# A change to a kernel

A Trainium2 kernel in Tile. Each change is traced through the code before it is run; then its result is given, and at the end why.

## The inputs

From the reference program:

~~~python
D_MODEL = 2048
BATCH = 1
SEQ = 256
DEPTH = 1
CHUNK = 64
Q_BLOCK = 128
EPS = 1e-6
ROPE_THETA = 10000.0
RET_HEADS = 8
RET_QK_DIM = 128
RET_V_DIM = 256
RET_QK_W = RET_HEADS * RET_QK_DIM
RET_V_W = RET_HEADS * RET_V_DIM
MLA_HEADS = 16
Q_LORA = 512
KV_LORA = 512
QK_NOPE = 128
QK_ROPE = 64
V_HEAD = 128
MLA_QK_DIM = QK_NOPE + QK_ROPE
MLA_V_W = MLA_HEADS * V_HEAD
D_FF = 4 * D_MODEL
IN_SPLITS = (RET_QK_W, RET_QK_W, RET_V_W, RET_V_W, Q_LORA, KV_LORA, QK_ROPE, D_MODEL, D_MODEL)
N_IN = sum(IN_SPLITS)
kernel_name = "hybrid_retention_mla_gated_encoder"
_drawn_inputs = setup_inputs
def setup_inputs(seed: int = 0) -> dict:
    key = jax.random.key(seed)
    ks = jax.random.split(key, 20)
    f32 = jnp.float32
    def nrm(k, shape, fan_in):
        return jax.random.normal(k, shape, f32) * (fan_in ** -0.5)
    def gain(k, shape):
        return 1.0 + 0.02 * jax.random.normal(k, shape, f32)
    x = jax.random.normal(ks[0], (BATCH, SEQ, D_MODEL), f32)
    start = jax.random.randint(ks[1], (BATCH, 1), 0, 4096, dtype=jnp.int32)
    positions = (start + jnp.arange(SEQ, dtype=jnp.int32)[None, :]).astype(jnp.int32)
    return {
        "x": x,
        "positions": positions,
        "norm_mix_g": gain(ks[2], (DEPTH, D_MODEL)),
        "w_in": nrm(ks[3], (DEPTH, D_MODEL, N_IN), D_MODEL),
        "ret_norm_g": gain(ks[4], (DEPTH, RET_V_W)),
        "w_ret_o": nrm(ks[5], (DEPTH, RET_V_W, D_MODEL), RET_V_W),
        "q_a_norm_g": gain(ks[6], (DEPTH, Q_LORA)),
        "w_q_b": nrm(ks[7], (DEPTH, Q_LORA, MLA_HEADS * MLA_QK_DIM), Q_LORA),
        "kv_a_norm_g": gain(ks[8], (DEPTH, KV_LORA)),
        "w_kv_b": nrm(ks[9], (DEPTH, KV_LORA, MLA_HEADS * (QK_NOPE + V_HEAD)), KV_LORA),
        "w_mla_o": nrm(ks[10], (DEPTH, MLA_V_W, D_MODEL), MLA_V_W),
        "w_out": nrm(ks[11], (DEPTH, D_MODEL, D_MODEL), D_MODEL),
        "norm_mlp_g": gain(ks[12], (DEPTH, D_MODEL)),
        "w_up": nrm(ks[13], (DEPTH, D_MODEL, D_FF), D_MODEL),
        "w_down": nrm(ks[14], (DEPTH, D_FF, D_MODEL), D_FF),
        "norm_f_g": gain(ks[15], (D_MODEL,)),
    }
def setup_inputs(seed=0):
    import zlib
    import numpy as np
    out = dict(_drawn_inputs(seed))
    spreads = {}
    factors = {'norm_mix_g': 3.887,
     'ret_norm_g': 22.912,
     'q_a_norm_g': 24.533,
     'kv_a_norm_g': 26.908,
     'norm_mlp_g': 12.366,
     'norm_f_g': 20.905}
    for name, (base, spread) in spreads.items():
        noise = np.random.default_rng([zlib.crc32(name.encode()), seed]).standard_normal(out[name].shape)
        drawn = base * np.exp(spread * noise) if base else spread * noise
        out[name] = __import__('jax').numpy.asarray(drawn.astype(out[name].dtype))
    for name, factor in factors.items():
        out[name] = (out[name] * factor).astype(out[name].dtype)
    return out
~~~

## The kernel

This version passes the check below. Parts that the changes do not touch are left out, as marked.

~~~python
import itertools
import math
from contextlib import ExitStack
import numpy as np
import concourse.bass as bass
import concourse.bacc as bacc
import concourse.tile as tile
from concourse import mybir
from concourse._compat import with_exitstack
from concourse.bass_utils import run_bass_kernel_spmd
F32 = mybir.dt.float32
F32R = mybir.dt.float32r
BF16 = mybir.dt.bfloat16
I32 = mybir.dt.int32
AF = mybir.ActivationFunctionType
ALU = mybir.AluOpType
P = 128
S = 256
D = 2048
KT = D // P
LORA = 512
LT = LORA // P
RH = 8
MH = 16
CHUNK = 64
DFF = 8192
FT = DFF // P
SU = 3
SJ = KT // 2
ST = SU * 1024 // P
EARLY, LATE = 6, 2
AHEAD = 4
PAIRED = 6
MAKE = 9, 2 * EARLY + 18
SUMS = (4, 7, 10), (0, 1, 2)
MANUAL = {getattr(mybir.EngineType, n) for n in ('Activation', 'DVE', 'PE', 'SP', 'Pool')}
SSF = 68
DP = FT // 2
KP = KT // 2
XC = 2, 10
# ... lines 41 to 46 stand in the diff
FETCH = 3, 6, 10, 13, 16
KEPT = 3
MORE = 3
EPS = 1e-6
QK_SCALE = float(192.0 ** -0.5)
LOWEST = -3.4e38
WARM = 8
MASKED = -3.0e38
MAGIC = 12582912.0
INV_2PI = float(np.float32(1.0 / (2.0 * math.pi)))
C1 = 6.25
C2 = 17.0 / 512.0
C3 = float(np.float32(2.0 * math.pi - C1 - C2))
PI_F = 3.1415925
V_MIX, V_RET, V_QA, V_KV, V_MLP, V_INV = 0, 16, 32, 36, 40, 56
N_VEC = 60
FIRSTS = 6
XN = (9, 13)
ANGLES = (0,) * 6 + (2,) * 8 + (0, 0)
FILL = 1, 1, 1, 1, 1, 1, 1, 1
LEAD = S + FIRSTS * P
C_ID, C_MASK = 0, 128
N_CONST = 512
def _consts():
    c = np.zeros((P, N_CONST), np.float32)
    c[:, C_ID : C_ID + P] = np.eye(P)
    p = np.arange(P)
    own = np.where(p[None, :] // CHUNK <= p[:, None] // CHUNK, 0.0, MASKED)
    c[:, C_MASK : C_MASK + 128] = own
    c[:, C_MASK + 256 : C_MASK + 384] = own
    return c
def _rope_cols():
    c = np.zeros((P, 4), np.float32)
    p = np.arange(P)
    inv64 = (10000.0 ** (-np.arange(64, dtype=np.float64) / 64)).astype(np.float32)
    inv32 = (10000.0 ** (-np.arange(32, dtype=np.float64) / 32)).astype(np.float32)
    c[:, 0] = np.tile(inv64, 2)
    c[:, 1] = np.tile(inv32, 4)
    c[:, 2] = np.where(p < 64, 1.0, -1.0)
    c[:, 3] = np.where(p % 64 < 32, 1.0, -1.0)
    return c
def _decay():
    lg = np.log(1.0 - 2.0 ** (-5.0 - np.arange(RH)))[None, :, None, None]
    m = np.arange(P)[:, None, None, None]
    n = np.arange(P)[None, None, None, :]
    diag = np.where(
        n // CHUNK < m // CHUNK, 0.0, np.exp(lg * np.abs(n - m))
    )
    diag = np.where(n // CHUNK > m // CHUNK, np.exp(lg * (n - m)), diag)
    off = np.exp(lg * (n + P - m))
    d = np.concatenate([diag, off], axis=2) * 128.0 ** -0.5
    return np.ascontiguousarray(d.reshape(P, RH, 256).astype(np.float32))
@with_exitstack
def block_kernel(ctx: ExitStack, tc: tile.TileContext, A):
    nc = tc.nc
    V, SC, G, PE = nc.vector, nc.scalar, nc.gpsimd, nc.tensor
    act = ctx.enter_context(tc.tile_pool(name="act", bufs=6))
    wp = ctx.enter_context(tc.tile_pool(name="wp", bufs=3))
    cp = ctx.enter_context(tc.tile_pool(name="cp", bufs=1))
    pmm = ctx.enter_context(tc.tile_pool(name="pmm", bufs=4, space=bass.MemoryType.PSUM))
    pat = ctx.enter_context(tc.tile_pool(name="pat", bufs=4, space=bass.MemoryType.PSUM))
    def big(name, dt=F32, shape=(P, KT, S)):
        return act.tile(list(shape), dt, tag="act16", name=name)
    class Pair:
        def __init__(self, name):
            self.t = [big(f"{name}{i}", F32R, (P, KT // 2, 2, S)) for i in range(2)]
        def both(self, k):
            return self.t[k // 8][:, k % 8].rearrange("p j n -> p (j n)")
        def hi(self, k, sl=slice(None)):
            return self.t[k // 8][:, k % 8, 0, sl]
        def lo(self, k, sl=slice(None)):
            return self.t[k // 8][:, k % 8, 1, sl]
        def span(self, k, n):
            b = self.t[k // 8][:, k % 8 : k % 8 + n]
            return b[:, :, 0], b[:, :, 1]
    class Lora:
        def __init__(self, t):
            self.t = t
        def both(self, k):
            return self.t[:, k].rearrange("p j n -> p (j n)")
# ... lines 127 to 130 left out
    def mmps(name):
        return pmm.tile([P, 512], F32, tag="mm", name=name)
    def atps(name):
        return pat.tile([P, 512], F32, tag="at", name=name)
# ... lines 135 to 137 left out
        dt, bufs = (F32, 5) if kind == "raw" else (F32R, 4)
        return wp.tile(shape, dt, tag=kind, bufs=bufs, name=f"{kind}{uid[0]}")
    def weights(src, shape, into=None):
        raw = wtile("raw", shape)
# ... lines 142 to 159 left out
    def t_unit(out, src, x):
        ws = [weights(src[:, half * HK : (half + 1) * HK], [P, HK, P]) for half in range(2)]
        for half, w in enumerate(ws):
            t_pass1(out, w, x, half * HK, HK, half == 0)
        for half, w in enumerate(ws):
            t_pass2(out, w, x, half * HK, HK, half == 1)
    def lora_pair(src, x, spare=False):
        hi, lo = weights(src, [P, 2, LT, P])
        for i in range(2):
            ps = (atps if spare and i else mmps)(f"lt{uid[0]}{i}")
# ... lines 170 to 174 left out
    def n_unit(outs, src, x, k0, nk, start, stop):
        for kh in range(0, nk, 2):
            w = weights(src[:, kh : kh + 2], [P, 2, 512])
            first, last = start and kh == 0, stop and kh == nk - 2
            for t, out in enumerate(outs):
# ... lines 180 to 188 left out
    def combine(pair, j, o, pool=None):
        n = o.shape[1]
        if pool:
            x, q = (
                pool.tile([P, n, 2, 2, P], F32, tag=f"mix{i}", bufs=1, name=f"mix{i}{uid[0]}_{j}") for i in range(2)
            )
            q = q.rearrange("p j k t n -> p j (k t) n")
        else:
            x, q = wtile("raw", [P, n, 2, 2, P]), wtile("raw", [P, n, 4, P])
        hi, lo = pair.span(2 * j, 2 * n)
        V.tensor_tensor(
            out=x.rearrange("p j k t n -> p (j k) (t n)"), in0=hi.bitcast(F32), in1=lo.bitcast(F32), op=ALU.add
        )
        a11, a12, a21, a22 = (x[:, :, k, t] for t in range(2) for k in range(2))
        a2, a5, a6, a4 = (q[:, :, f] for f in range(4))
        yield
        V.tensor_tensor(out=a2, in0=a11, in1=a12, op=ALU.subtract)
        V.tensor_tensor(out=a5, in0=a11, in1=a21, op=ALU.subtract)
        yield
        V.tensor_tensor(out=a6, in0=a2, in1=a21, op=ALU.subtract)
        V.tensor_tensor(out=a4, in0=a6, in1=a22, op=ALU.add)
        yield
        split(o[:, :, 0], o[:, :, 1], q)
    class Combos:
# ... lines 213 to 216 left out
        def make(self, c):
            if c % 2 == 0:
                self.t.append(big(f"{self.name}{c // 2}", F32R, (P, KT // 4, 2, 4, P)))
            return combine(self.pair, 2 * c, self.t[-1][:, c % 2 * 2 : c % 2 * 2 + 2])
# ... lines 221 to 227 left out
    slot = [0]
    env = {}
    def rings(pool, more, sraw, forms, big=None):
        slot[0] = -1
        env.update(pool=pool, more=more, sraw=sraw, forms=forms, big=big)
    def pair(shape):
# ... lines 234 to 237 left out
        if env["big"]:
            t = env["big"][:, slot[0] % (4 + more) - 4]
            n = math.prod(shape[1:])
            return [t[:, i, :n].rearrange("p (a b) -> p a b", a=shape[1]) for i in range(2)]
        return [
            pool.tile(shape, F32R, tag=f"more{kind}", bufs=more, name=f"more{kind}{uid[0]}_{slot[0]}")
            for kind in ("hi", "lo")
        ]
    class Step:
# ... lines 247 to 252 left out
            self.rb = wtile("raw", [P, 2, 512])
# ... lines 254 to 256 left out
                self.ra = wtile("raw", [P, 2, 512])
# ... lines 258 to 274 left out
        def middle(self):
            pass
        def mm(self, part):
            if part == 0 and self.j == 0:
                self.qs.update({f: (mmps if f in (3, 4, 2, 5) else atps)(f"zs{uid[0]}{f}") for f in (3, 4, 2, 5, 6, 1, 7)})
# ... lines 280 to 293 left out
    class Banks:
        def __init__(self, name, half, pairs, steps):
            self.name, self.half, self.q, self.rest = name, half, {}, {}
            self.left = {f: steps for f in range(1, 8)}
            self.left[0] = 0
            for f in ROLE.values():
                self.left[f] += 2 * (pairs - steps)
        def add(self, f, a, w):
            if f not in self.q:
                self.q[f] = (mmps if (f in ROLE.values()) == (self.half == 0) else atps)(f"{self.name}{self.half}{f}")
                start = True
            else:
                start = False
            self.left[f] -= 1
            q, (ah, al), (wh, wl) = self.q[f], a, w
            PE.matmul(q, ah, wh, start=start, stop=False)
            PE.matmul(q, ah, wl, start=False, stop=False)
            PE.matmul(q, al, wh, start=False, stop=self.left[f] == 0)
    class Tokens:
# ... lines 313 to 315 left out
        def load(self):
            pass
# ... lines 318 to 326 left out
    class Eight:
# ... lines 328 to 332 left out
            self.raw[part] = wtile("raw", [P, 2, 512])
            nc.sync.dma_start(self.raw[part], self.src[:, 1:3] if part else self.src[:, 0::3])
        def prep(self, part):
            if part == 0:
                self.h.prep()
            if self.into:
                if part == 0:
                    self.over = big(f"over{uid[0]}", F32R, (P, 2, 2, 2, 512))
# ... lines 341 to 355 left out
        def after(self, part):
            pass
# ... lines 358 to 400 left out
    def stream(parts, after):
        loaded = prepped = 0
        for n, (it, h) in enumerate(parts):
# ... lines 404 to 413 left out
    def product(parts, name, src, x, sets, tmp, at, done, order):
        count = sum(isinstance(p, Seven) for p, h in parts if h == 0)
        for half in range(len(at)):
            banks = Banks(name, half, KP, len(at[half]))
            def end(banks=banks, half=half):
                sums = partial(banks, tmp)
                late = max(at[half]) > KP - 3
                later.extend([d if late else 2 * d + 1, lambda: next(sums)] for d in range(2))
            def last(part, banks=banks, half=half):
                if part:
                    for t in range(2):
                        for c in range(2):
                            later.append([2 * t + c, lambda t=t, c=c: done(banks, t, c, 2 * half + c)])
            s = list(range(len(sets)))[: len(at[half])]
            n = [j for j in order if j not in s]
            for m in range(KP):
                if m in at[half]:
                    j = s.pop(0)
                    st = Seven(banks, src[half, j], Tokens(x, j, sets), count, end if m == max(at[half]) else None)
# ... lines 433 to 500 left out
    x = Pair("x")
# ... lines 502 to 507 left out
    firsts = [(mmps if j < 4 else atps)(f"first{j}") for j in range(FIRSTS)]
# ... lines 509 to 511 left out
    def angles():
        V.tensor_copy(posf, posi)
        yield
        for j, (ang, kk) in enumerate(turned):
            V.tensor_scalar(ang, posf, vec[:, V_INV + j : V_INV + j + 1], None, op0=ALU.mult)
            yield
            for _ in range(2):
# ... lines 519 to 529 left out
    with tc.manual_schedule(engines=MANUAL):
        rows, turning = [], angles()
        def fetch(k):
            t = lead0[:, N_VEC:] if k == 0 else wtile("raw", [P, LEAD])
# ... lines 534 to 538 left out
            rows.append(t)
# ... lines 540 to 543 left out
        for _ in range(WARM):
            PE.matmul(spin, cold[:, :P], cold, start=True, stop=True)
        for k in range(KT):
# ... lines 547 to 571 left out
            for _ in range(ANGLES[k]):
                next(turning, None)
    for _ in turning:
        pass
# ... lines 576 to 592 left out
    def table(j):
# ... lines 594 to 604 left out
        tabs.append((cos, sin))
# ... lines 606 to 621 left out
    qk = big("qk", shape=(P, 2, RH, S))
    class Turned:
# ... lines 624 to 626 left out
            self.raw[part] = wtile("raw", [P, HK, P])
# ... lines 628 to 632 left out
        def mm(self, part):
# ... lines 634 to 638 left out
            if part:
# ... lines 640 to 643 left out
                if i:
                    later.append([1, lambda: rope(qk[:, :, h], vals.pop(h), *tabs[0], 64)])
    vals = {}
    rv = big("rv", shape=(P, 2, D))
    def tokens(out, act):
        def done(banks, t, c, col):
            o = out[:, t, col * 512 : (col + 1) * 512]
            V.tensor_tensor(out=o, in0=banks.q[ROLE[t, c]], in1=banks.rest[t, c], op=ALU.add)
            later.append([1, lambda: SC.activation(o, o, act, scale=rx[:, t : t + 1])])
        return done
    def run(parts, after=lambda n: None):
# ... lines 655 to 658 left out
    def room(name, more, sraw, big=None):
# ... lines 660 to 662 left out
        rings(pool, more, sraw, pool.tile([P, 2, 2, 512], F32, name=f"{name}forms"), big)
        return ctx, pool, tmp
    spare = big("sparea", F32R, (P, 2, 2, 1024))
    sums = big("sumsa", shape=(P, 8, 512))
# ... lines 667 to 670 left out
    product(parts, "rv", A["w_rv"], x, xs, tmp, SEVEN["rv"], tokens(rv, AF.Copy), range(KP))
# ... lines 672 to 674 left out
    def gates(banks, t, c, col):
# ... lines 676 to 679 left out
        later.append([1, lambda: SC.activation(o, o, AF.Silu, scale=rx[:, t : t + 1])])
    product(parts, "rg", A["w_rg_s"], x, xs, tmp, SEVEN["rg"], gates, range(KP))
    making = iter([])
    def after(n):
# ... lines 684 to 688 left out
        if n in XC:
            i = 2 * XC.index(n)
            making = combine(x, i, xc[:, i : min(i + 2, 3)], ip)
        next(making, None)
# ... lines 693 to 696 left out
    ry = Pair("ry")
    def n_cols(name, src, x, c, between=()):
        pss = [mmps(f"{name}{c}{t}") for t in range(2)]
        todo = iter(between)
        for kq in range(4):
            n_unit(pss, src[4 * c + kq], x, 4 * kq, 4, kq == 0, kq == 3)
            fn = next(todo, None)
# ... lines 704 to 707 left out
    def lora_norm(s, parts):
# ... lines 709 to 714 left out
        for i, (t, c0, ps) in enumerate(parts):
# ... lines 716 to 744 left out
    def compress():
        for t in range(2):
            pkv.append([mmps(f"kv{t}"), mmps(f"kw{t}")])
# ... lines 748 to 760 left out
    def queries():
        pcq.extend(atps(f"cq{t}") for t in range(2))
        for k in range(0, KT, 2):
# ... lines 764 to 766 left out
            if k == 2:
                for _ in key_turn():
                    pass
            else:
                next(making, None)
# ... lines 772 to 781 left out
    if True:
        preps, sds, ons = {}, {}, {}
        def ret_gates():
            for g in range(2, RH // 2):
                pss = [mmps(f"rg{g}{t}") for t in range(2)]
# ... lines 787 to 807 left out
        def ret_scores(h):
            q, k = qk[:, 0, h], qk[:, 1, h]
            qs, ks, _, dec = preps[h]
# ... lines 811 to 828 left out
            on = rp.tile([P, 2, S], F32, tag="on", bufs=3, name=f"on{h}")
# ... lines 830 to 858 left out
        gates = itertools.chain(ret_gates(), kvs)
        for h in range(RH):
            next(gates, None)
# ... lines 862 to 866 left out
            for _ in range(FILL[h]):
                next(gates, None)
            ret_values(h)
        next(kvs)
        next(kvs)
        ret_out(RH - 2)
        next(kvs)
        next(kvs)
        ret_out(RH - 1)
        spare = big("spare", F32R, (P, 2, 2, 1024))
        m1 = big("m1", shape=(P, 2, D))
    for _ in range(4):
        next(kvs)
# ... lines 880 to 883 left out
    making = itertools.chain(combine(x, 3, xd, kp), *(combine(ry, j, yc[:, j : j + 1], kp) for j in range(yc.shape[1])))
    for _ in kvs:
        pass
# ... lines 887 to 891 left out
    for _ in making:
        pass
    xs.append(xd[:, 0])
    parts = product([], "gr", A["w_gret"], x, xs, tmp, SEVEN["gr"], tokens(m1, AF.Sigmoid), range(KP))
    def after(n):
# ... lines 897 to 899 left out
        elif n == gm_at:
            cc = big("cc", F32R, shape=(P, 2 * LT, 2, S))
            gm = big("gm", shape=(P, 2, D))
            turning = itertools.chain(lora_turn(1, cns[1]), lora_turn(0, cns[0]))
        if n >= gm_at + 1:
            next(turning, None)
    product(parts, "yr", A["w_ret_o"], ry, [yc[:, i] for i in range(yc.shape[1])], tmp, SEVEN["yr"], gated, range(KP))
    gm_at = len(parts)
    gm = cc = None
    product(
        parts, "gm", A["w_gmla"], x, xs, tmp, SEVEN["gm"], lambda *a: tokens(gm, AF.Sigmoid)(*a), range(KP)
    )
    turning = iter(())
    run(parts, after)
    kctx.close()
    lp.close()
    xctx.close()
    with ExitStack() as mctx:
        mp = mctx.enter_context(tc.tile_pool(name="mp", bufs=1))
        my = Pair("my")
        heads, probs, outs = {}, {}, {}
        vkp = big("vkp", F32R, (P, 8, 512))
        kcross = vkp[:, 4].rearrange("p (j n) -> p j n", j=2)
        kround = vkp[:, 7].rearrange("p (j n) -> p j n", j=2)
        kfull = mp.tile([P, 2, P], F32, name="kfull")
        G.memset(kfull, 0.0)
        sides = [slice(64 * j, 64 * j + 64) for j in range(2)]
        for j, b in enumerate(sides):
            V.tensor_copy(kfull[b, j], kpe[b, :P])
            SC.copy(kround[b, j], kpe[b])
            SC.copy(kcross[b, 1 - j], kpe[b])
        for j, b in enumerate(sides):
            other = sides[1 - j]
            for t in range(2):
                SC.copy(kround[other, j, t * P : (t + 1) * P], kfull[other, j])
            V.tensor_tensor(out=kcross[b, j], in0=kpe[b], in1=kround[b, j].bitcast(F32), op=ALU.subtract)
        def mla_scores(h):
            q0, qs, k0, ks = heads.pop(h)
            pe0, ps = heads[h // 2, "pe"]
            j = h % 2
            pS = atps(f"ms{h}")
            PE.matmul(pS[:, :P], q0, k0, start=True, stop=False)
            PE.matmul(pS[:, :P], pe0[:, :P], kfull[:, j], start=False, stop=True)
            mm3(pS[:, P:384], (qs[:, 0], qs[:, 1]), (ks[:, 0], ks[:, 1]), stop=False)
            PE.matmul(pS[:, P:384], ps[:, j], kcross[:, j], start=False, stop=False)
            PE.matmul(pS[:, P:384], ps[:, j], kround[:, j], start=False, stop=True)
            pr = mp.tile([P, 384], F32, tag="pr", bufs=3, name=f"pr{h}")
            mx = mp.tile([P, 32], F32, tag="mx", bufs=4, name=f"mx{h}")[:, :4]
            parts = (slice(0, P), slice(P, 384))
            for j, sl in enumerate(parts):
                V.tensor_tensor_reduce(
                    pr[:, sl], pS[:, sl], mask[:, sl], QK_SCALE, LOWEST, ALU.add, ALU.max, mx[:, j : j + 1]
                )
            V.tensor_scalar(mx[:, :2], mx[:, :2], -1.0, None, op0=ALU.mult)
            for j, sl in enumerate(parts):
                SC.activation(
                    pr[:, sl], pr[:, sl], AF.Exp, bias=mx[:, j : j + 1],
                    accum_out=mx[:, 2 + j : 3 + j],
                )
            V.reciprocal(mx[:, 2:], mx[:, 2:])
            for j, sl in enumerate(parts):
                SC.activation(pr[:, sl], pr[:, sl], AF.Copy, scale=mx[:, 2 + j : 3 + j])
            probs[h] = pr
        def mla_turn(h):
            pr = probs[h]
            pT = atps(f"mt{h}")
            for b in range(3):
                PE.transpose(pT[:, b * P : (b + 1) * P], pr[:, b * P : (b + 1) * P], ident)
            pt = mp.tile([P, P], F32, tag="pt", bufs=2, name=f"pt{h}")
            SC.copy(pt, pT[:, S:384])
            pp = mp.tile([P, 2, S], F32R, tag="pp", bufs=2, name=f"pp{h}")
            split(pp[:, 0], pp[:, 1], pT[:, :S])
            probs[h] = pt, pp
        def mla_values(h):
            pt, pp = probs.pop(h)
            vs, v1 = heads[h // 4, "v"]
            if h % 2 == 0:
                outs[h // 2] = atps(f"my{h}")
            pm = outs[h // 2]
            o = (h % 2) * S
            es = slice(h % 4 * P, (h % 4 + 1) * P)
            mm3(pm[:, o : o + S], (vs[:, 0, es], vs[:, 1, es]), (pp[:, 0], pp[:, 1]))
            PE.matmul(pm[:, o + P : o + S], v1[:, es], pt, start=False, stop=True, skip_group_check=True)
            if h % 2 == 1:
# ... lines 984 to 990 stand in the diff
            for i, ps in lora_pair(A["w_qpe"][g // 2, :, j0 : j0 + 2], cq, g == 0):
                join(raw[:, i], ps)
                if i:
                    pe = mp.tile([P, 2, S], F32, tag="pe", bufs=2, name=f"pe{g}")
                    rope(pe, raw, *tabs[1], 32)
                    pes = vkp[:, 5 + g % 2].rearrange("p (i j n) -> p i j n", i=2, j=2)
                    for j, b in enumerate(sides):
                        SC.copy(pes[b, :, j], pe[b, :, P:])
                        V.tensor_tensor(
                            out=pes[sides[1 - j], :, j],
                            in0=pe[b, :, P:],
                            in1=pes[b, :, j].bitcast(F32),
                            op=ALU.subtract,
                        )
                    for n in range(2):
                        heads[2 * g + n, "pe"] = pe[:, n], pes[:, n]
                yield
            for jj in range(2):
                js = slice(2 * jj, 2 * jj + 2)
                qh = []
                for i, ps in lora_pair(A["w_qn"][g, :, js], cq, g == jj == 0):
                    h = 4 * g + 2 * jj + i
                    q0 = mp.tile([P, S], F32, tag="q0", bufs=6, name=f"q0{h}")
                    qs = mp.tile([P, 2, P], F32R, tag="qs", bufs=6, name=f"qs{h}")
                    join(q0, ps)
                    split(qs[:, 0], qs[:, 1], q0[:, P:])
                    qh.append((q0[:, :P], qs))
                    yield
                for i, ps in lora_pair(A["w_kn"][g, :, js], ckv, g == jj == 0):
                    h = 4 * g + 2 * jj + i
                    k0 = mp.tile([P, S], F32, tag="k0", bufs=6, name=f"k0{h}")
                    ks = mp.tile([P, 2, S], F32R, tag="ks", bufs=6, name=f"ks{h}")
                    join(k0, ps)
                    split(ks[:, 0], ks[:, 1], k0)
                    heads[h] = (*qh[i], k0[:, :P], ks)
                    yield
            pss = [mmps(f"v{g}{t}") for t in range(2)]
            for kh in range(2):
                n_unit(pss, A["w_v"][g, :, 2 * kh : 2 * kh + 2], ckv, 2 * kh, 2, kh == 0, kh == 1)
                yield
            vs = vkp[:, 2 * (g % 2) : 2 * (g % 2) + 2]
            split(vs[:, 0], vs[:, 1], pss[0])
# ... lines 1033 to 1048 stand in the diff
        )
        def mla_attention(g):
            plan = {}
            slots = SLOTS[g == 3]
            for fn, when in zip((mla_scores, mla_turn, mla_values), slots):
                for i in range(4):
                    plan.setdefault(when[i], []).append((fn, 4 * g + i))
            for slot in range(max(plan) + 1):
                for fn, h in plan.get(slot, ()):
                    fn(h)
                yield
        def interleave(a, b):
            for _ in a:
                next(b, None)
            for _ in b:
                pass
        for g in range(4):
# ... lines 1066 to 1071 stand in the diff
        pT = ps(name)
        for j in range(2):
            for t in range(2):
                o = j * S + t * P
                PE.transpose(pT[:, o : o + P], x[:, t, (kt + j) * P : (kt + j + 1) * P], ident)
        return pT
    def mlp_turn(c, jj, d, ps=atps):
        kt = 4 * c + 2 * jj
        pT = transposed(f"ht{c}{jj}", hn, kt, ps)
        def cut():
            for j in range(2):
                g = vec[:, V_MLP + kt + j : V_MLP + kt + j + 1]
                split(hT.hi(kt + j), hT.lo(kt + j), pT[:, j * S : (j + 1) * S], scale=g)
        later.append([d, cut])
    def merge_turn(c, jj, ps):
        kt = 4 * c + 2 * jj
        pT = transposed(f"mt{c}{jj}", gm, kt, ps)
        later.append([1, lambda: split(*mg.span(kt, 2), pT.rearrange("p (j n) -> p j n", j=2))])
    zp = ctx.enter_context(tc.tile_pool(name="zp", bufs=1))
    hidd = ctx.enter_context(tc.tile_pool(name="hidd", bufs=1, space=bass.MemoryType.DRAM))
    hc = Combos("hc", hT)
    ssh = cp.tile([P, 2, 4], F32, name="ssh")
    rh2 = cp.tile([P, 2], F32, name="rh2")
    wctx = ExitStack()
# ... lines 1096 to 1102 stand in the diff
    def merged(banks, t, c):
        o = (2 * banks.half + c) * 512
        cs = slice(o, o + 512)
        g, p = gm[:, t, cs], banks.q[ROLE[t, c]]
        if banks.rest:
            r = banks.rest[t, c]
            V.tensor_tensor(out=r, in0=p, in1=r, op=ALU.add)
            p = r
        V.tensor_tensor(out=g, in0=p, in1=g, op=ALU.mult)
        V.tensor_tensor(out=g, in0=g, in1=m1[:, t, cs], op=ALU.add)
    def entry(c, t):
        return hn[:, t, c * 512 : (c + 1) * 512]
    def summed(c, t, ps):
        h = entry(c, t)
        V.tensor_tensor(out=h, in0=ps, in1=h, op=ALU.add)
        later.append([0, lambda: SC.activation(ps, h, AF.Square, accum_out=ssh[:, t, c : c + 1])])
    class Chunk:
        def __init__(self, c, m, outs):
            self.c, self.m, self.outs = c, m, outs
        def load(self, part):
            self.raw = wtile("raw", [P, 2, 512])
            k = self.m % 2 * 2
            nc.sync.dma_start(self.raw, A["w_out"][4 * self.c + self.m // 2][:, k : k + 2])
        def prep(self, part):
            self.w = pair([P, 2, 512])
            split(*self.w, self.raw)
        def mm(self, part):
            c, m, outs = self.c, self.m, self.outs
            if m == 0:
                outs.extend(atps(f"wo{c}{t}") for t in range(2))
            for t in range(2):
                n_tile(outs[t], self.w, mg, t, 2 * m, 2, m == 0, m == 7)
            if m == 7:
                later.extend([t * (c == 0), lambda t=t: summed(c, t, outs[t])] for t in range(2))
    def over(banks):
        def fn(part):
            if part:
                for i, (t, c) in enumerate(((0, 0), (1, 0), (0, 1), (1, 1))):
                    later.append([i, lambda t=t, c=c: merged(banks, t, c)])
        return fn
    def in_pairs(banks, src, x, seq, used, then, over):
        count, steps = sum(k == 7 for k, _ in seq), 0
        for k, j in seq:
            h = Tokens(x, j, used)
            if k == 7:
                steps += 1
                def end():
                    sums = partial(banks, wsums)
                    later.extend([d, lambda: next(sums)] for d in range(2))
                    then()
                it = Seven(banks, src[j], h, steps - 1, end if steps == count else None)
                parts.extend((it, part) for part in range(4))
            else:
                it = Eight(banks, src[j], h)
                parts.extend((it, part) for part in range(2))
# ... lines 1158 to 1172 stand in the diff
        parts.extend((Chunk(c, m, outs), 0) for m in range(8))
    def turned_at(n, c, d, ps=atps):
        for jj in range(2):
            at(n + jj, lambda jj=jj: mlp_turn(c, jj, d, ps))
    wob = Banks("wo", 0, KP, len(FINAL))
    def raised():
        def fn(t):
            for c in range(2):
                h, r = entry(2 + c, t), wob.rest[t, c]
                V.tensor_tensor(out=h, in0=h, in1=r, op=ALU.add)
        later.extend([2 + t, lambda t=t: fn(t)] for t in range(2))
    def ended(part):
        if part:
            for i, (c, t) in enumerate(((0, 0), (0, 1), (1, 0), (1, 1))):
                later.append([i, lambda t=t, c=c: summed(2 + c, t, wob.q[ROLE[t, c]])])
    seq = [(7 if j in FINAL else 8, j) for j in FORDER]
    used = {j: wsets[:, i] for i, j in enumerate(FINAL)}
    def final(seq, then):
        return in_pairs(wob, A["w_out_s"], mg, seq, used, raised, then)
    final(seq[:HEAD], None)
    mid = len(parts)
    chunks(0)
    final(seq[HEAD:], ended)
    at(base + 1, lambda: nc.sync.dma_start(hn, A["x"].rearrange("(t p) d -> p t d", p=P)))
    for i in range(4):
        at(base + 3 + i, lambda i=i: merge_turn(2 + i // 2, i % 2, atps))
    at(base + FSETS, lambda: makings.append(combine(mg, FINAL[0], wsets[:, :2])))
    for jj in range(2):
        at(mid + 9, lambda jj=jj: mlp_turn(0, jj, jj + 1))
    at(base + MAKE0, lambda: makings.append(hc.make(0)))
    last = len(parts)
    chunks(1)
    turned_at(last + 3, 2, 1)
    turned_at(last + 4, 3, 1)
    off = len(parts)
    turned_at(off, 1, 0)
    at(off + 2, lambda: makings.append(hc.make(1)))
    def moments():
        for t in range(2):
            V.reduce_sum(rh2[:, t : t + 1], ssh[:, t], axis=mybir.AxisListType.X)
        V.tensor_scalar(rh2, rh2, 1.0 / D, EPS, op0=ALU.mult, op1=ALU.add)
        V.reciprocal(rh2, rh2)
    at(off + 6, moments)
    hid = [
        hidd.tile([P, 2, S], F32, name=f"hid{i}") if i in WHOLE else hidd.tile([P, 2, 2, S], F32, name=f"hid{i}")
        for i in range(FT // 2)
    ]
    zctx = ExitStack()
    def store(pair, t):
        if pair in WHOLE:
            G.dma_start(hid[pair], t)
            return
        d = zd.tile([P, 2, 2, S], F32R, tag="hd", bufs=3, name=f"hd{pair}")
        SC.copy(d[:, 0], t)
        def rest():
            V.tensor_tensor(out=d[:, 1], in0=t, in1=d[:, 0].bitcast(F32), op=ALU.subtract)
            G.dma_start(hid[pair], d.bitcast(F32))
        later.append([1, rest])
    def held(name):
        return zp.tile([P, 2, S], F32, tag="hs", bufs=5, name=name)
    def square(pair, ps):
        t = held(f"hs{pair}")
        SC.activation(t, ps.rearrange("p (j n) -> p j n", j=2), AF.Relu)
        SC.activation(t, t, AF.Square)
        store(pair, t)
    open_pairs = {}
    class Unit:
        def __init__(self, i, order, between=None):
            self.i, self.order, self.between, self.raw, self.ws = i, order, between, {}, {}
        def load(self, part):
            self.raw[part] = wtile("raw", [P, HK, P])
            k = (part ^ self.order) * HK
            nc.sync.dma_start(self.raw[part], A["w_up"][self.i][:, k : k + HK])
        def prep(self, part):
            hi, lo = pair([P, HK, P])
            split(hi, lo, self.raw.pop(part))
            self.ws[part] = hi, lo
        def mm(self, part):
            if part == 0:
                self.ps = (mmps if self.i < 4 else atps)(f"z{self.i}")
# ... lines 1253 to 1260 left out
        def evict(self):
# ... lines 1262 to 1273 left out
            later.append([2, rest])
# ... lines 1275 to 1284 left out
    def step(u, j, qs):
        def end():
            sums = s_end(qs, zo[:, 0].rearrange("p (t c) n -> p t c n", t=2), zo[:, 1])
            next(sums)
            later.extend([d, lambda: next(sums)] for d in SUMS[u == SU - 1])
# ... lines 1290 to 1294 left out
    def drain(n):
        def fn(part):
            for _ in range(n[part]):
# ... lines 1298 to 1302 left out
    slots = [(u, j, h) for u in range(SU) for j in range(SJ) for h in (1, 3)][:-1]
# ... lines 1304 to 1310 left out
    for u in range(SU):
        qs = {}
        for j in range(SJ):
            st = step(u, j, qs)
            for h in range(4):
                parts.append((st, h))
# ... lines 1317 to 1320 left out
    for n, i in enumerate(range(FT - ST - LATE, FT - ST)):
# ... lines 1322 to 1327 left out
    class Hidden:
# ... lines 1329 to 1342 left out
        def mix(self):
            self.q = None
            if self.j not in sets:
# ... lines 1346 to 1351 left out
                if len(sets) < len(WHOLE) and n % 4 == 0:
                    combs[n // 4] = big(f"comb{n // 4}", F32R, (P, 4, 2, 4, P))
# ... lines 1354 to 1373 left out
    class Kept(Eight):
        def mm(self, part):
            pass
        def narrow(self, t, c):
            last = mmps("dnlast")
# ... lines 1379 to 1394 left out
    def finish(half, t, c, n, lo=0, hi=512):
# ... lines 1396 to 1405 left out
    def placed(seven, at):
        s, n = list(seven), [j for j in (*range(ST // 2, DP), *range(ST // 2)) if j not in seven]
        return [(s if m in at else n).pop(0) for m in range(DP)]
# ... lines 1409 to 1425 left out
    both = [Banks("dn", half, DP, len(at)) for half, at in enumerate(DS)]
    extra = [j for j in range(DP) if j not in WHOLE][: len(DS[1]) - len(WHOLE)]
    again = list(WHOLE)
    for i, j in enumerate(extra):
# ... lines 1430 to 1432 left out
    for half, banks in enumerate(both):
        at = DS[half]
        def end(banks=banks):
# ... lines 1436 to 1439 left out
            later.extend([2 * d + 1, lambda: next(sums)] for d in range(2))
            later.extend([2 * d + 5, lambda d=d: spread(d)] for d in range(2))
        for m, j in enumerate(orders[half]):
# ... lines 1443 to 1446 left out
            if m in at:
                st = Seven(banks, A["w_down"][half, j], Hidden(j), count, end if m == max(at) else None)
                parts += [(st, h) for h in range(4)]
                count += 1
            elif half and m >= DP - KEPT:
                kept.append(Kept(banks, A["w_down"][half, j], Hidden(j), m != DP - 2))
# ... lines 1453 to 1456 left out
    def after(n):
# ... lines 1458 to 1460 left out
        if makings and (n < off + 2 * EARLY or n % 2 == 0):
            if next(makings[0], makings) is makings:
                makings.pop(0)
        if n == off - 1:
            wctx.close()
            zd = zctx.enter_context(tc.tile_pool(name="zd", bufs=1))
            env["forms"] = big("forms", shape=(P, 4, 2, 512))
# ... lines 1468 to 1470 left out
        if n == off + 3:
            keep = hidd.tile([P, 2, D], F32, name="hnkeep")
            SC.dma_start(keep, hn)
            zo = big("zo", shape=(P, 2, 4, 512))
        elif n - off in MAKE:
            makings.append(hc.make(2 + MAKE.index(n - off)))
        at = hooks.get(n, -1)
        if at == 0:
            hn2 = big("hn2", shape=(P, 2, D))
            gt = big("gt", shape=(P, 2, D))
        if 0 <= at < 4:
            t, part = at % 2, slice(at // 2 * 1024, at // 2 * 1024 + 1024)
            nc.sync.dma_start(hn2[:, t, part], keep[:, t, part])
        elif at == 4:
            nc.sync.dma_start(gt[:, 0], A["norm_f_g"].partition_broadcast(P))
        elif at == len(FETCH):
            for t in range(2):
                for c in range(2):
                    def one(t=t, c=c):
                        later.append([1, finish(0, t, c, c)])
                    later.append([2 * t + c, one])
                    later.append([6 + 2 * t + c, lambda t=t, c=c: scale(t, c)])
# ... lines 1493 to 1594 left out
~~~

## The check

Each version is built for the chip and then run in the instruction-level simulator with its race detector on. The run must end, and the outputs must be finite and agree with the reference within bounds. A version can fail by a data race, a semaphore race, a deadlock, NaN or inf, wrong values, a read of memory that it has not written, or a refusal by the build. The simulator fills memory that was never written with NaN and refuses most reads of bytes that still belong to an earlier tile. Tile gives a tile its slot at its first write; tiles of one tag take their slots in the order in which the code first writes them, while other ready work may be reordered; a deadlock over slots is found when the kernel is built.

## Change 1, to the kernel above

~~~diff
--- before.py
+++ after.py
@@ -41,6 +41,7 @@
 EARLIES = 7, 15, 60
 SEVEN = {"rg": ((2, 4, 5),), "rv": ((2, 4, 5), (2, 4, 5)), "gr": ((1, 3, 5, 6), (2, 4, 5)), "yr": ((2, 4, 5), (2, 4, 5)), "gm": ((3, 5, 6), (2, 4, 5))}
 DS = (3, 6, 8, 11, 13, 16, 18, 20, 22, 24, 26), (3, 5, 7, 9, 11, 13, 15, 17, 19, 21, 23, 25, 27)
+MADE, MERGE, MORDER = 2, 1, ((8, 4), (8, 5), (7, 0), (8, 6), (7, 1), (7, 2), (7, 3), (8, 7))
 FINAL, FORDER, FSETS, HEAD, MAKE0 = (4, 5), (0, 1, 2, 3, 6, 4, 5, 7), 8, 3, 35
 WHOLE = (14, 17, 20, 23, 26, 30, 31, 8, 9, 10, 11)
 EVERY = 3
@@ -984,7 +985,6 @@
                 pv = outs.pop(h // 2).rearrange("p (j n) -> p j n", j=2)
                 split(*my.span(h - 1, 2), pv)
         cq, ckv = Lora(cc[:, :LT]), Lora(cc[:, LT:])
-        mg = Pair("mg")
         def mla_projections(g):
             j0 = 2 * (g % 2)
             raw = rope_pool.tile([P, 2, S], F32, tag="val", bufs=2, name=f"raw{g}")
@@ -1033,16 +1033,22 @@
             v1 = mp.tile([P, 512], F32, tag="v1", bufs=2, name=f"v1{g}")
             SC.copy(v1, pss[1])
             heads[g, "v"] = vs, v1
-        mob = [Banks("mo", half, KP, n) for half, n in enumerate((0, 3))]
+        msets = big("msets", F32R, (P, 4, 2, 4, P))
+        mob = [Banks("mo", half, KP, n) for half, n in enumerate((0, 4))]
         def mla_out_begin():
             rings(None, 0, False, None)
+            todo = itertools.chain(*(combine(my, 2 * i, msets[:, 2 * i : 2 * i + 2]) for i in range(2)))
             for j in range(6):
                 d = Eight(mob[0], A["w_mla_o"][0, j], Tokens(my, j, None))
                 for part in range(2):
                     d.load(part)
                     d.prep(part)
                     d.mm(part)
+                    if 2 * j + part >= MADE:
+                        next(todo, None)
                     yield
+            for _ in todo:
+                pass
         SLOTS = (
             ((0, 2, 4, 6), (4, 6, 8, 10), (6, 8, 10, 12)),
             ((0, 1, 2, 3), (4, 5, 7, 8), (6, 7, 9, 10)),
@@ -1066,6 +1072,7 @@
             interleave(mla_projections(g), mla_attention(g - 1) if g else iter(()))
         interleave(mla_out_begin(), mla_attention(3))
     rctx.close()
+    mg = Pair("mg")
     hn = big("hn", shape=(P, 2, D))
     hT = Pair("hT")
     def transposed(name, x, kt, ps):
@@ -1096,7 +1103,7 @@
     mw = wctx.enter_context(tc.tile_pool(name="mw", bufs=1))
     wsums = mw.tile([P, 4, 512], F32, name="wsums")
     wforms = mw.tile([P, 2, 2, 512], F32, name="wforms")
-    wsets = mw.tile([P, 3, 2, 4, P], F32R, name="wsets")
+    wsets = mw.tile([P, 2, 2, 4, P], F32R, name="wsets")
     parts, plan, makings = [], {}, []
     def at(n, fn):
         plan.setdefault(n, []).append(fn)
@@ -1158,15 +1165,13 @@
         if over:
             it.after = over
     def mo_half(half, seq):
-        used = [wsets[:, i] for i in range(3)]
+        used = [msets[:, i] for i in range(4)]
         in_pairs(mob[half], A["w_mla_o"][half], my, seq, used, lambda: None, over(mob[half]))
     mo_half(0, ((8, 6), (8, 7)))
-    at(0, lambda: makings.append(combine(my, 0, wsets[:, :2])))
-    at(3, lambda: makings.append(combine(my, 2, wsets[:, 2:])))
     base = len(parts)
-    mo_half(1, ((8, 3), (8, 4), (8, 5), (8, 6), (7, 0), (7, 1), (7, 2), (8, 7)))
+    mo_half(1, MORDER)
     for i in range(4):
-        at(base + 3 + i, lambda i=i: merge_turn(i // 2, i % 2, mmps))
+        at(base + MERGE + i, lambda i=i: merge_turn(i // 2, i % 2, mmps))
     base = len(parts)
     def chunks(c):
         outs = []
~~~

### Trace

1. The diff in order.
   - A constant line adds MADE = 2, MERGE = 1 and MORDER.
   - `mg = Pair("mg")` moves from inside the `mctx` block to after `rctx.close()`. This touches tag act16 (6 slots of 16 KiB).
   - `msets` is a new act16 tile, (P, 4, 2, 4, P) F32R.
   - `mob[1]` goes from 3 to 4 Seven steps.
   - `mla_out_begin` runs two combines over `my`, with raw-tag scratch.
   - `wsets` shrinks from 3 sets to 2.
   - `mo_half` reads `msets`, and the two `at` combines vanish.
   - Half 1 follows MORDER, and its merge turns start at base + 1 instead of base + 3.

2. `msets` size and slot. 4·2·4·128·4 B is 16384 B, exactly one act16 slot. The live act16 tiles in the MLA phase are m1, gm, cc, my0, my1 and vkp, which makes six. Can a seventh get in? Its first write is the `split` at the end of a combine, inside `mla_out_begin`. That generator starts only after `interleave(mla_projections(3), mla_attention(2))` is exhausted. The last reads of `cc` (`lora_pair(..., cq)`, `lora_pair(..., ckv)`, `n_unit(..., ckv, ...)`) are in `mla_projections`, so cc is released and its slot serves msets. No release in that chain waits on msets.

3. The slots after that. `merge_turn(0..1)` writes kt = 0, 2, 4, 6, all in mg.t[0]. It takes vkp's slot, whose last readers are in attention(3), before the parts begin. mg.t[1] is written only by `merge_turn(2..3)`, from the second base + 3. my0 is read by the half 0 Eights, the two combines and half 1's Sevens (7, 0) to (7, 3), whose raw forms 1, 3 and 7 come from my.t[0]; half 1's Eights are pairs 4 to 7 (k = 8..15, my.t[1]). So my0, my1 and msets all end with half 1 and serve hn, mg1 and hT0. The printed count is again m1, gm, mg0 plus three freed slots, the same number as before. No cycle appears. The left-out lines show no further big tile here, and none is assumed.

4. The contents of the sets. For i = 0, `combine(my, 0, msets[:, 0:2])` has n = 2 and reads `span(0, 4)`, k = 0..3. For i = 1, `combine(my, 2, msets[:, 2:4])` reads `span(4, 4)`, k = 4..7, which stays inside t[0]. So msets[:, m] holds pair m for m = 0..3, and `used[j]` is asked for by (7, 0), (7, 1), (7, 2), (7, 3). Are those k written in time? `mla_values` writes head h at `my.span(h - 1, 2)`. Heads 0 to 7 belong to attention(0) and (1), exhausted with projections(1) and (2). The bytes exist.

5. Do the generators finish? A combine has three yields, so its fourth `next` does the split and the chain runs straight on into the second combine. Both end on the eighth `next`. Calls happen for 2j + part = 2..11, which is ten, and `for _ in todo` catches any rest. Both sets are therefore complete before the parts.

6. The raw ring has 5 slots. x and q of a combine hold two of 4 KiB each, and each Eight part holds one that `prep` empties. At the hand-over, the old q is split before the new x is written. The peak is about three, plus whatever DMAs run ahead into free slots. Every release depends on DVE or ACT work whose inputs already exist. The operands are SBUF F32 tensors starting at partition 0, so the engine rules are met.

7. MORDER covers 4, 5, 0, 6, 1, 2, 3, 7, each once. `Banks("mo", 1, 8, 4)` sets left = 4 for f = 1..7, and adds 2·(8 − 4) = 8 for the role banks. Four Eights give two k-tiles each, 8 adds; four Sevens give one product per form. The stop flag falls on the last add. `count` is 4, so `end` hangs on (7, 3), followed by the two parts of (8, 7), the same tail as before.

8. Merge timing. `merged` for half 0 is queued after part base − 1 with delays 0, 1, 2, 3 for (t, c) = (0,0), (1,0), (0,1), (1,1). `merge_turn(0, ·)` at base + 1 and base + 2 needs the first two. `merge_turn(1, ·)` at base + 3 and base + 4 needs all four. Is delay 3 traced before the hook at base + 3? The `stream` lines are left out, but another use fixes them. Chunk(1, 7) is part off − 1, queues `summed` with delay 0, and `turned_at(off, 1, 0)` transposes that data at hook off. So delay d queued at part n precedes hook n + 1 + d. From n = base − 1, delay 1 precedes base + 1 and delay 3 precedes base + 3. The fit is tight but sufficient. The one reservation is that `it.after` may be called at another point within the part than `mm`; a call still inside part base − 1 leaves the count intact.

9. PSUM banks of tag mm. Half 0's four role banks are read by `merged`. Four merge turns follow at base + 1..4, and (7, 0) starts at base + 4 with its three non-role banks in mm. Could the overlap lock? Suppose merges 1 and 2 still hold banks when the Seven wants three: the last one waits for merge 1's `split`. That reads only finished transposes, and its destination mg0 has the vkp slot. Then merge 3 plus three Seven banks is four. The Seven banks are held until `partial`, but nothing needs a fifth bank for good. Half 1's role banks sit in tag at, four of four, and no merge turn for half 0 asks for one there. The Trainium skill's PSUM page says two engines on one bank × quadrant collide; each bank here passes by a tracked release.

10. `wsets` with two sets: FINAL = (4, 5) gives `wsets[:, 0]` and `wsets[:, 1]`, and the combine writes `wsets[:, :2]`. No printed line uses index 2. Its removed early users also remove the write-after-read against FINAL's combine. The mw pool shrinks by 4 KiB.

11. The move of `mg`: its printed users (merge_turn, Chunk, final, combine) all come after the new line, and `mla_out_begin` does not name it.

12. Weighing. The riskiest access is the read of gm by `merge_turn(1, 0)` at base + 3 behind `merged(1, 1)`; the delay rule taken from hook off closes it, with one left-out order as the residue. The second is the act16 slot of msets, closed by the end of projections(3). No fault stands, so the forecast is a correct run.

Verdict before the run: it passes the check (chance of passing: 80 in 100).

### Result

The version passed the check.

## Why change 1 passed

A near version deadlocked:

~~~text
DeadlockException: Deadlock detected!
Tile raw800_7442 (needed by I-7443, InstDMACopy from kernel.py::335) is waiting for a slot of tag 'raw' of pool 'wp' (bufs=5); all of that tag's slots are held by raw779_7247, raw784_7318, raw789_7377, raw796_7421, raw799_7433.
Tile mt11_7302 (needed by I-7303, InstMatmult from kernel.py::1083) is waiting for a slot of tag 'mm' of pool 'pmm' (bufs=4); all of that tag's slots are held by mo12_7273, mo13_7255, mo15_7277, mo16_7295.
If the tiles on a line above must be live at the same time, raise bufs= for their tag or give some of them another tag.
  line 1596, in kernel: with tile.TileContext(nc, schedule_with_timeline_sim=True) as tc:
~~~

From that version to this one:

~~~diff
--- before.py
+++ after.py
@@ -42,5 +42,5 @@
 SEVEN = {"rg": ((2, 4, 5),), "rv": ((2, 4, 5), (2, 4, 5)), "gr": ((1, 3, 5, 6), (2, 4, 5)), "yr": ((2, 4, 5), (2, 4, 5)), "gm": ((3, 5, 6), (2, 4, 5))}
 DS = (3, 6, 8, 11, 13, 16, 18, 20, 22, 24, 26), (3, 5, 7, 9, 11, 13, 15, 17, 19, 21, 23, 25, 27)
-MADE, MERGE, MORDER = 2, 3, ((8, 4), (8, 5), (7, 0), (8, 6), (7, 1), (7, 2), (7, 3), (8, 7))
+MADE, MERGE, MORDER = 2, 1, ((8, 4), (8, 5), (7, 0), (8, 6), (7, 1), (7, 2), (7, 3), (8, 7))
 FINAL, FORDER, FSETS, HEAD, MAKE0 = (4, 5), (0, 1, 2, 3, 6, 4, 5, 7), 8, 3, 35
 WHOLE = (14, 17, 20, 23, 26, 30, 31, 8, 9, 10, 11)
~~~

The tightest resource is tag 'mm' of pool 'pmm', with `bufs=4`. `Banks.add` gives half 1 an `mmps` bank for every form outside `ROLE.values()`. The message shows these as mo12, mo13, mo15 and mo16, which is all four slots. They stay live across the Sevens until `partial` runs after (7, 3).

A merge turn needs one more 'mm' bank for its transposes. MORDER puts two Eights of two parts first, so (7, 0) covers parts base + 4 to base + 7. With MERGE = 1 the last turn, mt11, is at base + 4, Seven's first part, and asks before the forms have taken every slot. Its `split` then frees its bank for a later form.

The near version had MERGE = 3, which put mt11 at base + 6. By then the four forms held every slot. Its transpose likely stood ahead of the remaining Seven matmuls on the tensor queue. On that reading the forms could not finish and the weights could not drain; the message does show raw800 waiting on a full 'raw' ring.

The rule comes from the message and the code's `bufs=4`: a bank wanted in the middle of a group whose own banks fill the tag cannot be granted before the group's banks are released, and the build deadlocks if that release waits behind the request. The build found the deadlock, so no program reached a chip.

The trace in hindsight. Step 9 looked at the deciding place, but with a wrong count. It says "three non-role banks in mm" and "merge 3 plus three Seven banks is four". The message names four, mo12, mo13, mo15 and mo16, so merge 3 plus the Seven banks is five. "nothing needs a fifth bank for good" therefore does not show safety; the early request does. The printed `self.left[0] = 0` before the `ROLE.values()` loop hints that form 0 is a role.

Step 5 is false in "Both end on the eighth `next`": six yields end on the seventh. Ten calls still cover that.

Step 8 is too wide in saying that `merge_turn(1, ·)` "needs all four": it transposes kt = 4 to 7, which are columns 512 to 1023 of gm, so it needs only `merged` for (0,1) and (1,1), with delays 2 and 3. The bound at base + 3 is unchanged. Step 8 inferred the delay order around the left-out `stream` lines. The pass settles that doubt for the simulator, and the act16 doubt of steps 2 and 3 for the build.

To carry over. When a reordered product opens its Strassen-like form banks early, count those of each PSUM tag from the code, form 0 included. Then check that every short-lived user of the tag asks for its bank before those forms fill it, or only after their release.
